# A change to a kernel

A Trainium2 kernel in raw Bass. Each change is traced through the code before it is run; then its result is given, and at the end why.

## The inputs

From the reference program:

~~~python
D_MODEL = 2048
BATCH = 1
SEQ = 512
DEPTH = 1
D_MIX = D_MODEL
GROUP_W = D_MIX // 4
S5_W = GROUP_W
S5_CH = 16
S5_GROUPS = S5_W // S5_CH
S5_STATE = 64
S5_DT_MIN = 1e-3
S5_DT_MAX = 1e-1
LRU_W = GROUP_W
LRU_HEADS = 8
LRU_HEAD_DIM = LRU_W // LRU_HEADS
LRU_C = 8.0
CONV_K = 4
RW_W = GROUP_W
RW_HEAD_DIM = 64
RW_HEADS = RW_W // RW_HEAD_DIM
RW_DECAY_LORA = 32
RW_AAA_LORA = 32
RW_GATE_LORA = 96
RW_COLS = 3 * RW_W + RW_DECAY_LORA + RW_AAA_LORA + RW_GATE_LORA
RW_LN_EPS = 64e-5
SSD_W = GROUP_W
SSD_HEAD_DIM = 64
SSD_HEADS = SSD_W // SSD_HEAD_DIM
SSD_GROUPS = 2
SSD_STATE = 128
SSD_CHUNK = 128
SSD_XBC = SSD_W + 2 * SSD_GROUPS * SSD_STATE
IN_COLS = S5_W + 2 * LRU_W + RW_COLS + SSD_W + SSD_XBC + SSD_HEADS
MOE_GROUPS = 8
MOE_PER_GROUP = 8
MOE_EXPERTS = MOE_GROUPS * MOE_PER_GROUP
MOE_TOPK = 2
MOE_DFF = 384
MOE_BLOCK = 128
NORM_EPS = 1e-6
kernel_name = 'hybrid_s5_rglru_rwkv7_ssd_hmoe'
~~~

The reference program's inputs, by name, type and shape:

~~~text
x: float32 [1, 512, 2048]
norm_mix: float32 [1, 2048]
w_in: float32 [1, 2048, 4776]
w_out: float32 [1, 2048, 2048]
s5_lambda_re: float32 [1, 32, 64]
s5_lambda_im: float32 [1, 32, 64]
s5_b_re: float32 [1, 32, 64, 16]
s5_b_im: float32 [1, 32, 64, 16]
s5_c_re: float32 [1, 32, 16, 64]
s5_c_im: float32 [1, 32, 16, 64]
s5_d: float32 [1, 512]
s5_log_dt: float32 [1, 32]
s5_w_glu: float32 [1, 512, 512]
s5_b_glu: float32 [1, 512]
s5_gain: float32 [1, 512]
lru_conv_w: float32 [1, 4, 512]
lru_conv_b: float32 [1, 512]
lru_wa: float32 [1, 8, 64, 64]
lru_ba: float32 [1, 512]
lru_wx: float32 [1, 8, 64, 64]
lru_bx: float32 [1, 512]
lru_a_param: float32 [1, 512]
lru_gain: float32 [1, 512]
rw_mu: float32 [1, 1696]
rw_w0: float32 [1, 512]
rw_w2: float32 [1, 32, 512]
rw_a0: float32 [1, 512]
rw_a2: float32 [1, 32, 512]
rw_g2: float32 [1, 96, 512]
rw_k_k: float32 [1, 512]
rw_k_a: float32 [1, 512]
rw_r_k: float32 [1, 8, 64]
rw_ln_w: float32 [1, 512]
rw_ln_b: float32 [1, 512]
ssd_conv_w: float32 [1, 4, 1024]
ssd_conv_b: float32 [1, 1024]
ssd_dt_bias: float32 [1, 8]
ssd_a_log: float32 [1, 8]
ssd_d: float32 [1, 8]
ssd_norm_w: float32 [1, 512]
norm_ffn: float32 [1, 2048]
moe_w_group: float32 [1, 2048, 8]
moe_b_group: float32 [1, 8]
moe_w_expert: float32 [1, 2048, 64]
moe_b_expert: float32 [1, 64]
moe_w1: float32 [1, 64, 2048, 384]
moe_w3: float32 [1, 64, 2048, 384]
moe_w2: float32 [1, 64, 384, 2048]
norm_final: float32 [2048]
~~~

## The kernel

This version passes the check below. Parts that the changes do not touch are left out, as marked.

~~~python
import itertools
from contextlib import ExitStack
import concourse.bass as bass
from concourse import mybir
P = 128
F32 = mybir.dt.float32
I32 = mybir.dt.int32
ALU = mybir.AluOpType
ACT = mybir.ActivationFunctionType
AX = mybir.AxisListType.X
T = 512
D = 2048
NC = D // P
NTT = T // P
# ... lines 15 to 23 left out
RC = 64
# ... lines 25 to 29 left out
NG, NPG, NE, FF = 8, 8, 64, 384
B = 64
GR = P // B
NJ = NC // GR
NQ = 4 // GR
DG = D // GR
JM = T // B
NBLK = NE + 2 * T // B
NROW = 4096
# ... lines 39 to 46 left out
class Steps:
    def __init__(self, eng, sem):
        self.eng, self.sem, self.n = eng, sem, 0
        self.last = None
    def do(self, ins):
        ins.then_inc(self.sem, 1)
        self.n += 1
        self.last = (self.sem, self.n)
    def tell(self, ins, sem, value):
        ins.then_inc(sem, 1)
        self.last = (sem, value)
    def settle(self):
        self.eng.wait_ge(*self.last)
# ... lines 60 to 76 left out
def build(nc, I, out):
    with ExitStack() as ctx:
        def sb(name, shape, dt=F32):
            return ctx.enter_context(nc.sbuf_tensor(name, shape, dt))
        def sem(name):
            return ctx.enter_context(nc.semaphore(name))
        big = sb("big", [P, 96, 512])
# ... lines 84 to 106 left out
        ident = sb("ident", [P, P])
# ... lines 108 to 113 left out
        st = sb("st", [P, 64])
# ... lines 115 to 125 left out
        ps = [ctx.enter_context(nc.psum_tensor(f"ps{i}", [P, 512], F32)) for i in range(8)]
# ... lines 127 to 140 left out
        BK_ = big[:, 78:86, :].rearrange("p a n -> p (a n)").rearrange("p (j c a t) -> p j c a t", j=WT, c=NRC, a=2)
# ... lines 142 to 182 left out
        def wide(i, n=4):
            return big[:, i:i + n, :].rearrange("p a n -> p (a n)")
# ... lines 185 to 196 left out
        yb = [wide(74 + 2 * k, 2)[:, 0:DG] for k in range(2)]
# ... lines 198 to 200 left out
        sil = [big[:, 92 + k, 256:256 + FC * B] for k in range(2)]
        rt = wide(84, 12)[:, 128:]
        x2d = nc.dram_tensor("x2_rows", (T, D), F32, kind="Internal").ap()
        yd = nc.dram_tensor("y_rows", (2 * T, D), F32, kind="Internal").ap()
        x2g = x2d.rearrange("t (g n) -> (t g) n", g=GR)
        ydg = yd.rearrange("t (g n) -> (t g) n", g=GR)
        def rv(i, *shape):
            n = 1
            for z in shape:
                n *= z
            v_ = rt[:, 320 * i:320 * i + n]
            names = "abc"[:len(shape)]
            return v_ if len(shape) == 1 else v_.rearrange("p (" + " ".join(names) + ") -> p " + " ".join(names),
                                                            **{k: z for k, z in zip(names, shape)})
        tokv = rt[:, 5700:5708]
        gcol = rt[:, 5720:5721]
        blockt = wide(82)[:, 0:2 * NTT * NBLK].rearrange("p (q b) -> p q b", b=NBLK)
        slot1 = rt[:, 4928:4928 + 2 * NTT * B].rearrange("p (q t) -> p q t", t=B)
# ... lines 219 to 228 stand in the diff
        gix, six = ([sb(f"{n}{k}", [P, 1], I32) for k in range(2)] for n in ("gix", "six"))
        fills, at = {}, {}
        def plan(name, bank):
# ... lines 232 to 288 left out
        plan("slots", 7)
# ... lines 290 to 302 left out
        assert total == 16 * PO
        X_PARTS = [16 * 9, 16 * 9, 16 * 8, 16 * 8]
        x2_in, ssx_ok, msx_ok, rsx_ok = (sem(n) for n in ("x2_in", "ssx_ok", "msx_ok", "rsx_ok"))
# ... lines 306 to 320 stand in the diff
        sconv_ok, silu_ok, z_ok = sem("sconv_ok"), sem("silu_ok"), sem("z_ok")
        xe_ok, seg_ok, segx_ok = (sem(n) for n in ("xe_ok", "seg_ok", "segx_ok"))
        ssq2_ok = sem("ssq2_ok")
# ... lines 324 to 332 left out
        x_io = [sem(f"x_io{i}") for i in range(NTT)]
# ... lines 334 to 361 left out
        for s, (c0, wd) in enumerate(slabs):
            parts = [(0, P), (P, P)] if wd == SW else [(0, LW + LA), (LW + LA, LG + SH)]
            for j, (c, w) in enumerate(parts):
# ... lines 365 to 367 left out
        proj_at = {d: n + 1 for n, (_, _, _, d) in enumerate(tiles)}
# ... lines 369 to 372 left out
        def flat(x):
            return x.rearrange("p h t -> p (h t)")
        xtp_ok = sem("xtp_ok")
# ... lines 376 to 386 stand in the diff
            if lv == 1:
                return [("pre", c0), ("pre", c0 + 1), ("t", c0, 0)]
            if lv:
                return [("t", c0, lv - 1), ("u", c0, lv - 1)]
            return [("t", c0 - 2, LEV - 1), ("u", c0 - 2, LEV - 1)] if c0 else [("prep", k) for k in range(3)]
        def params(eng, tab, dst, done):
            for name, (r, n) in tab.items():
                src = I[name]
# ... lines 395 to 397 left out
                eng.dma_start(dst[r:r + n, :], flat.rearrange("(r c) -> r c", c=P)).then_inc(done, 16)
        block = ctx.enter_context(nc.Block())
        @block.sync
        def _(sp):
            for i in range(NTT):
                sp.dma_start(xs[:, i, :], I["x"][0, P * i:P * (i + 1), :]).then_inc(x_io[i], 16)
            wv = I["w_in"][0].rearrange("(c p) n -> p c n", p=P)
            for s, (c0, wd) in enumerate(slabs):
# ... lines 406 to 408 left out
                if s == 5:
                    sp.wait_ge(g_tr, 8)
                    sp.dma_start(wglu, I["s5_w_glu"][0].rearrange("(k p) n -> p k n", p=P)).then_inc(wglu_in, 16)
                if s >= 2:
                    sp.wait_ge(proj_ok, max(n + 1 for n, t in enumerate(tiles) if t[0] == s - 2))
# ... lines 414 to 432 left out
            for m in range(4):
                sp.dma_start(xpart[m % 4], x_part(m, I["x"][0])).then_inc(x_io[m % 4], 16)
            for m in range(14):
# ... lines 436 to 440 left out
                sp.dma_start(x_part(m, x2d), xpart[m % 4]).then_inc(x_io[m % 4], 16)
                if m + 4 < 16:
                    sp.wait_ge(x_io[m % 4], 16 * (2 * (m // 4) + 3))
                    sp.dma_start(xpart[m % 4], x_part(m + 4, I["x"][0])).then_inc(x_io[m % 4], 16)
# ... lines 445 to 455 left out
            for j in range(4):
                sp.wait_ge(x_io[j], X_PARTS[j])
# ... lines 458 to 464 left out
            sp.dma_start(gffn[:].rearrange("p (g c) -> p g c", g=GR), I["norm_ffn"][0].rearrange("(g p c) -> p g c", g=GR, c=NJ)).then_inc(gain_in, 16)
            def load13(e, k, w):
                sp.dma_start(W13[k][w].rearrange("p (g c) f -> p g c f", g=GR),
                             I[("moe_w1", "moe_w3")[w]][0][e].rearrange("e (g p c) f -> p (e g) c f", g=GR, c=NJ)).then_inc((w1_in, w3_in)[w][k], 16)
            def load2(e, k):
                sp.dma_start(W2[k], I["moe_w2"][0][e].rearrange("e (p c) n -> p (e c) n", c=FC)).then_inc(w2_in[k], 16)
            load13(slice(0, 1), 0, 1)
            sp.wait_ge(padd_ok, 16)
            load13(slice(0, 1), 0, 0)
            b, n = at[("h2", 7)]
            sp.wait_ge(full[b], n + 1)
            sp.wait_ge(ssx_ok, 8)
            sp.wait_ge(spill01, 32)
            load2(slice(0, 1), 0)
            b, n = at[("out", 4 * NTT - 1)]
            sp.wait_ge(free[b], n + 1)
            load13(slice(1, 2), 1, 0)
            b, n = at[("h2", 4 * NTT - 1)]
            sp.wait_ge(full[b], n + 1)
            sp.wait_ge(ssx_ok, 4 * NTT)
            sp.wait_ge(spill, 32)
# ... lines 486 to 514 stand in the diff
            g.do(nc.gpsimd.memset(ident[:], 0.0))
            nc.gpsimd.memset(ones[:], 1.0)
            nc.gpsimd.memset(zero[:], 0.0)
# ... lines 518 to 524 left out
            nc.gpsimd.iota(tk[:, 0:FINE], pattern=[[1, FINE]], base=0, channel_multiplier=0,
                           allow_small_or_imprecise_dtypes=True)
            nc.gpsimd.iota(tk[:, FINE:], pattern=[[FINE, COARSE]], base=0, channel_multiplier=0,
# ... lines 528 to 532 left out
            nc.gpsimd.affine_select(out=ident[:], in_=ident[:], compare_op=ALU.not_equal, fill=1.0, base=0,
                                    pattern=[[-1, P]], channel_multiplier=1).then_inc(mask_ok, 1)
# ... lines 535 to 590 left out
            for c in range(NSC):
# ... lines 592 to 594 left out
                nc.gpsimd.tensor_tensor(ATRI[c % 2], sds[:, 3, SH * c:SH * c + SH].unsqueeze(2).to_broadcast([P, SH, P]),
                                        tri[:].unsqueeze(1).to_broadcast([P, SH, P]), ALU.mult).then_inc(atri_ok, 1)
            def out_add(m):
# ... lines 598 to 600 left out
                pool.wait_ge(x_io[m % 4], 16 * (2 * (m // 4) + 2))
# ... lines 602 to 612 left out
            nc.gpsimd.memset(big[:, 87, 0:256], 0.0).then_inc(uz_ok, 1)
            pool.wait_ge(moved_in, 32)
            for c0 in range(0, NRC, 2):
# ... lines 616 to 626 left out
                for lv in range(LEV):
                    for c in (c0, c0 + 1):
                        if lv == 0:
                            pool.wait_ge(am_ok, c + 1)
                        elif lv > 1:
# ... lines 632 to 637 left out
                for m in ends[where]:
                    out_add(m)
            pool.wait_ge(rwy_ok, WT)
# ... lines 641 to 646 stand in the diff
            nc.gpsimd.memset(rv(8, 320)[:, 64:128], 1.0)
            nc.gpsimd.iota(tokv.rearrange("p (k i) -> p k i", k=2), pattern=[[T, 2], [P, NTT]], base=1, channel_multiplier=1, **fl)
            nc.gpsimd.memset(rv(0, 320)[:, 8:9], 0.0).then_inc(ri_ok, 1)
            for k in range(2):
# ... lines 651 to 696 stand in the diff
            act.wait_ge(zero_ok, 1)
            params(act, PB, prmB, prmB_in)
            mu = I["rw_mu"]
            act.dma_start(prmB[MU_LORA:MU_LORA + 1, 0:LW + LA], mu[:, 3 * W:3 * W + LW + LA]).then_inc(prmB_in, 16)
            act.dma_start(prmB[MU_LORA + 1:MU_LORA + 2, 0:LG], mu[:, 3 * W + LW + LA:]).then_inc(prmB_in, 16)
            nc.scalar.activation(st[:, 40:41], epsb[:], ACT.Sqrt)
            for i in range(NTT):
                act.wait_ge(x_io[i], 16)
                if i:
                    act.wait_ge(ssq_ok, i)
                nc.scalar.activation(wide(88), xs[:, i, :], ACT.Square, accum_out=st[:, i:i + 1]).then_inc(ssq_ok, 1)
                act.wait_ge(ssq_ok, i + 1)
                nc.scalar.activation(st[:, 4 + i:5 + i], st[:, i:i + 1], ACT.Sqrt, bias=epsb[:], scale=1.0 / D).then_inc(rs_ok, 1)
            act.dma_start(ldt[:], I["s5_log_dt"][0].rearrange("(g u) -> g u", u=2)).then_inc(ldt_in, 16)
            act.dma_start(prmC[16:32, :], I["s5_lambda_re"][0].rearrange("(g u) n -> g (u n)", u=2)).then_inc(s5_in, 16)
            act.dma_start(prmC[32:48, :], I["s5_lambda_im"][0].rearrange("(g u) n -> g (u n)", u=2)).then_inc(s5_in, 16)
            for r, w in enumerate(("s5_b_re", "s5_b_im")):
                act.dma_start(rawB[:, r], I[w][0].rearrange("(g u) n h -> (u n) g h", u=2)).then_inc(s5_in, 16)
            for r, w in enumerate(("s5_c_re", "s5_c_im")):
                for u in range(2):
                    act.dma_start(dupC[:, r, :, u, :], I[w][0].rearrange("(q g) h n -> (g h) q n", q=WT)).then_inc(s5_in, 16)
            for k, w in enumerate(("ssd_dt_bias", "ssd_a_log", "ssd_d")):
                act.dma_start(cbc[:, k, :], I[w].to_broadcast([P, SH])).then_inc(cbc_in, 16)
            act.dma_start(loraW[0:LW, 0, :], I["rw_w2"][0]).then_inc(gates_in, 16)
            act.dma_start(loraW[LW:LW + LA, 0, :], I["rw_a2"][0]).then_inc(gates_in, 16)
            act.dma_start(loraW[0:LG, 1, :], I["rw_g2"][0]).then_inc(gates_in, 16)
# ... lines 723 to 908 left out
            def square(n):
# ... lines 910 to 912 left out
                if n > 1:
                    act.wait_ge(ssx_ok, n - 1)
                nc.scalar.activation(squares[:, n % 2, :], x2[i][:, 512 * ncol:512 * ncol + 512], ACT.Square,
                                     accum_out=st[:, 48 + n:49 + n]).then_inc(ssx_ok, 1)
# ... lines 917 to 923 left out
            def root(i):
                act.wait_ge(msx_ok, i + 1)
                nc.scalar.activation(st[:, 24 + i:25 + i], st[:, 20 + i:21 + i], ACT.Sqrt).then_inc(rsx_ok, 1)
            for n in range(4 * NTT):
# ... lines 928 to 930 left out
                if n == 0:
                    act.dma_start(rbias[:, 0:NG], I["moe_b_group"].to_broadcast([P, NG])).then_inc(cbc_in, 16)
                    act.dma_start(rbias[:, NG:], I["moe_b_expert"].to_broadcast([P, NE])).then_inc(cbc_in, 16)
# ... lines 934 to 939 left out
            act.wait_ge(re_ok, 1)
            nc.scalar.activation(rv(6, NTT, NG), rv(6, NTT, NG), ACT.Exp).then_inc(re_ok, 1)
            act.wait_ge(re_ok, 3)
# ... lines 943 to 949 stand in the diff
                nc.scalar.activation(uv[k][:, 0, :], ps[2][:, 0:FF], ACT.Copy, scale=scal[k][:, 1:2]).then_inc(u_ok, 1)
                act.wait_ge(xg_in[k], 16 * (r + 1))
                wait_y_out(act, r, k)
                nc.scalar.activation(yb[k], xg[k], ACT.Copy, scale=scal[k][:, 2:3]).then_inc(pre_ok[k], 1)
                act.wait_ge(hT_ok, 2 * r + k + 1)
# ... lines 955 to 968 stand in the diff
            v = Steps(dve, dve_s)
            dve.wait_ge(mask_ok, 1)
            def rms_diag(i):
                dve.wait_ge(rs_ok, i + 1)
                v.do(nc.vector.reciprocal(st[:, 8 + i:9 + i], st[:, 4 + i:5 + i]))
                v.settle()
                v.tell(nc.vector.tensor_scalar(rdiag[:, P * i:P * i + P], ident[:], st[:, 8 + i:9 + i], None, ALU.mult), setup_ok, i + 1)
# ... lines 976 to 1002 left out
            def op(out, a, b, o):
                v.do(nc.vector.tensor_tensor(out, a, b, o))
            def sc(out, a, s1, s2=None, o0=ALU.mult, o1=None):
                if s2 is None:
                    v.do(nc.vector.tensor_scalar(out, a, s1, None, o0))
                else:
                    v.do(nc.vector.tensor_scalar(out, a, s1, s2, o0, o1))
# ... lines 1010 to 1151 left out
            def conv_to(done, out, src, name, q, rows, at):
                col = (A if name == "lru" else Bc)
                v.do(nc.vector.tensor_scalar(out, src, col(name + "_conv_w", 3 * rows + q), col(name + "_conv_b", q), MUL, ADD))
                for sh in (1, 2, 3):
                    v.settle()
                    ins = nc.vector.scalar_tensor_tensor(out=out[:, sh:], in0=src[:, 0:T - sh],
# ... lines 1158 to 1269 left out
            for c in range(NSC):
# ... lines 1271 to 1274 left out
                for k in range(2):
                    src, done = got(("row", c, k))
                    for j in range(4):
                        ins = nc.vector.tensor_scalar(dm[:, 4 * k + j], src[:, P * j:P * j + P], sd[7][:, c, 4 * k + j:4 * k + j + 1], 0.0,
# ... lines 1279 to 1389 left out
            for a, x in enumerate((ra, K_)):
                for j in range(WT):
                    ins = nc.vector.tensor_tensor(BK_[:, j, :, a, :], *(y[:, j, :].rearrange("p (c t) -> p c t", t=RC) for y in (x, winv)), MUL)
# ... lines 1393 to 1478 left out
            def h2_stats(i):
                dve.wait_ge(ssx_ok, 4 * i + 4)
# ... lines 1481 to 1503 left out
            def first(idx, x, m, t):
# ... lines 1505 to 1512 left out
            dve.wait_ge(ri_ok, 1)
            L = rv(4, NTT, NG + NE)
            dve.wait_ge(rsx_ok, NTT)
            for i in range(NTT):
                ins = nc.vector.scalar_tensor_tensor(out=L[:, i], in0=src[:, (NG + NE) * i:(NG + NE) * (i + 1)], scalar=st[:, 24 + i:25 + i],
# ... lines 1518 to 1525 left out
            sm = [rt[:, 5600 + 4 * j:5604 + 4 * j] for j in range(12)]
# ... lines 1527 to 1531 left out
            dve.wait_ge(re_ok, 2)
# ... lines 1533 to 1544 left out
            first(i1, es, m1, t8)
            op(oh, i8, bc(i1, 8), ALU.is_equal)
# ... lines 1547 to 1551 left out
            first(i2, es, m2, t8)
            v.tell(nc.vector.tensor_tensor(gate[:, 1, :], m2, m1, SUB), re_ok, 3)
            v.do(nc.vector.scalar_tensor_tensor(out=e1, in0=gi, scalar=8.0, in1=i1, op0=MUL, op1=ADD))
            v.do(nc.vector.scalar_tensor_tensor(out=e2, in0=gi, scalar=8.0, in1=i2, op0=MUL, op1=ADD))
            v.settle()
            i64 = rv(1, NBLK)[:, 0:NE].unsqueeze(1).to_broadcast([P, NTT, NE])
# ... lines 1558 to 1564 stand in the diff
            v.do(nc.vector.reciprocal(gate[:, 0, :], gate[:, 0, :]))
            v.settle()
            op(gate[:, 0, :], gate[:, 0, :], gs, MUL)
# ... lines 1568 to 1571 left out
            nb, pend, pst = (rv(7, 320)[:, 32 + 64 * j:96 + 64 * j] for j in range(3))
            sc(nb, src[:, NTT * NE:NTT * NE + NE], 1.0, -0.5 * B - 0.5, ALU.max, ADD)
            v.settle()
            sc(nb, nb, 1.0 / B, MAGIC, MUL, ADD)
            v.settle()
            sc(nb, nb, -MAGIC, float(B), ADD, MUL)
            v.settle()
            v.do(nc.vector.tensor_tensor_scan(pend, rv(8, 320)[:, 64:128], nb, float(B * (NE - 1)), MUL, ADD))
            v.settle()
            op(pst, pend, nb, SUB)
# ... lines 1582 to 1586 left out
            both = rt[:, 3200:3840].rearrange("p (k n) -> p k n", k=2)[:, :, 0:NTT * NE]
            dest8, b8, s8 = (rt[:, 5648 + 8 * j:5656 + 8 * j] for j in range(3))
            v.do(nc.vector.scalar_tensor_tensor(out=dif, in0=rv(1, NBLK)[:, 0:NE], scalar=float(B), in1=pst, op0=MUL, op1=SUB))
            rank = src[:, 0:NTT * NE].rearrange("p (i e) -> p i e", i=NTT)
            op(place, rank, pst.unsqueeze(1).to_broadcast([P, NTT, NE]), ADD)
            v.settle()
            v.tell(nc.vector.scalar_tensor_tensor(out=fits, in0=rank, scalar=float(B), in1=dif.unsqueeze(1).to_broadcast([P, NTT, NE]),
# ... lines 1594 to 1597 left out
            op(both, both, place.rearrange("p i e -> p (i e)").unsqueeze(1).to_broadcast([P, 2, NTT * NE]), MUL)
            v.settle()
            red(dest8.rearrange("p (k i) -> p k i", k=2), both.rearrange("p k (i e) -> p k i e", e=NE), ADD)
            v.settle()
            sc(b8, dest8, 1.0 / B, 0.5 / B - 0.5, MUL, ADD)
            v.settle()
            sc(b8, b8, MAGIC, MAGIC, ADD, SUB)
# ... lines 1605 to 1614 stand in the diff
            sc(rv(3, 320)[:, 4:5], rv(3, 1), float(NE), None, ADD)
            v.settle()
            red(rv(3, 320)[:, 1:2], rv(9, NE), ADD)
            op(rv(3, 320)[:, 4:5], rv(3, 320)[:, 3:4], rv(3, 320)[:, 4:5], MUL)
            v.settle()
            sc(rv(3, 320)[:, 1:2], rv(3, 320)[:, 1:2], float(NE - 1), None, ALU.min)
# ... lines 1621 to 1631 stand in the diff
            v.settle()
            v.tell(nc.vector.scalar_tensor_tensor(out=row, in0=tab, scalar=float(GR), in1=none, op0=MUL, op1=ADD), *done)
            v.settle()
            op(wrap, wrap, row, ADD)
# ... lines 1636 to 1663 stand in the diff
                for h in range(2):
                    cs = slice(NJ // 2 * h, NJ // 2 * h + NJ // 2)
                    dve.wait_ge(xtp_ok, 4 * r + 2 * k + 1 + h)
                    nc.vector.tensor_tensor(xT[k][:, cs, :].rearrange("p c (g t) -> p c g t", g=GR),
                                            ps[h][:, 0:NJ * P // 2].rearrange("p (c g t) -> p c g t", c=NJ // 2, g=GR),
                                            g4[:, cs].unsqueeze(3).to_broadcast([P, NJ // 2, GR, B]), MUL).then_inc(xT_ok, 1)
            def block_(r, k, nr, nk):
# ... lines 1671 to 1677 stand in the diff
                dve.wait_ge(pre_ok[k], r + 1)
                for q in range(NQ):
                    cs = slice(512 * q, 512 * q + 512)
                    nc.vector.scalar_tensor_tensor(out=yb[k][:, cs], in0=ps[5 + q][:], scalar=scal[k][:, 0:1], in1=yb[k][:, cs],
                                                   op0=MUL, op1=ADD).then_inc(y_ok[k], 1)
# ... lines 1683 to 1704 stand in the diff
            pe.wait_ge(prmB_in, 16 * (len(PB) + 2))
            nc.tensor.transpose(ps[6][:, 128:256], prmB, ident[:]).then_inc(prm_tr, 1)
            for m in range(NTT * 4):
# ... lines 1708 to 1717 left out
            def s5_params():
                pe.wait_ge(prm_in, 16 * len(PA))
                nc.tensor.transpose(ps[6][:, 0:128], prmA, ident[:]).then_inc(prm_tr, 1)
                pe.wait_ge(setup_ok, LDT)
                pe.wait_ge(s5_in, 16 * 8)
                nc.tensor.transpose(ps[7][:, 0:48], prmC, ident[0:48, 0:48]).then_inc(prm_tr, 1)
# ... lines 1724 to 2112 left out
            x2_turn(4 * NTT - 1)
            logits(4 * NTT - 2)
            logits(4 * NTT - 1)
            def keep_busy(times):
# ... lines 2117 to 2123 stand in the diff
            for j in range(NTT):
                n = NTT - j
                last = nc.tensor.matmul(o[:, NE * (j + 1):NE * (NTT + 1)], ones[:], ohs[:, j:j + 1, :].to_broadcast([P, n, NE]),
# ... lines 2127 to 2143 stand in the diff
                    last = nc.tensor.matmul(o[B * g:B * g + B, 0:2 * NBLK], slot1[:, q, :], blockv[:, q].rearrange("p v b -> p (v b)"),
                                            start=(q == 0), stop=(q == 2 * NTT - 1))
            last.then_inc(done, 1)
# ... lines 2147 to 2153 stand in the diff
                    pe.wait_ge(xz_ok, k + 1)
                for h in range(2):
                    if not (first and k == 0):
                        pe.wait_ge(xT_ok, 4 * r + 2 * k - 1 + h)
                    pe.sem_inc(passed, 1)
                    for j in range(NJ // 2):
                        c = NJ // 2 * h + j
                        last = nc.tensor.transpose(ps[h][:, P * j:P * j + P], xg[k].rearrange("t (p c) -> t c p", c=NJ)[:, c], ident[:])
                    last.then_inc(xtp_ok, 1)
            def up(r, k, first):
                pe.wait_ge(xT_ok, 4 * r + 2 * k + 2)
                for w in range(2):
                    pe.wait_ge((w1_in, w3_in)[w][k], 16 * (r + 1))
                    if not (first and k == 0):
                        pe.wait_ge((u_ok, v_ok)[w], 2 * r + k)
                    for j in range(NJ):
                        for g in range(GR):
                            last = nc.tensor.matmul(ps[2 + w][B * g:B * g + B, 0:FF], xT[k][:, j, B * g:B * g + B], W13[k][w][:, NJ * g + j, :],
                                                    start=(j == 0), stop=(j == NJ - 1))
                    last.then_inc(up_ok, 1)
            def gather_hidden(r, k, first):
# ... lines 2175 to 2178 left out
                for w in range(2):
                    for m in range(FC):
                        o = ps[4][:, B * (FC * w + m):B * (FC * w + m) + B]
                        last = nc.tensor.matmul(o, uv[k][:, w, :].rearrange("p (t c) -> p c t", c=FC)[:, m], stacked[:], start=True, stop=True)
                last.then_inc(hT_ok, 1)
            def down(r, k, first):
                pe.wait_ge(hid_ok, 2 * r + k + 1)
                pe.wait_ge(w2_in[k], 16 * (r + 1))
                if k == 1:
                    pe.wait_ge(y_ok[0], NQ * r + NQ)
                elif not first:
                    pe.wait_ge(y_ok[1], NQ * r)
                for m in range(FC):
                    for q in range(NQ):
                        for g in range(GR):
                            n = NQ * g + q
# ... lines 2195 to 2215 stand in the diff
    from concourse import mybir as _mybir
    from concourse.bass_utils import run_bass_kernel_spmd as _run
    nc = _bacc.Bacc("TRN2", target_bir_lowering=False, num_devices=1)
# ... lines 2219 to 2228 left out
~~~

## The check

Each version is built for the chip and then run in the instruction-level simulator with its race detector on. The run must end, and the outputs must be finite and agree with the reference within bounds. A version can fail by a data race, a semaphore race, a deadlock, NaN or inf, wrong values, a read of memory that it has not written, or a refusal by the build. The simulator fills memory that was never written with NaN and refuses most reads of bytes that still belong to an earlier tile.

## Change 1, to the kernel above

~~~diff
--- before.py
+++ after.py
@@ -219,10 +219,13 @@
         block1 = rt[:, 1280:1280 + 2 * NTT * NBLK].rearrange("p (q b) -> p q b", b=NBLK)
         blockv = wide(74)[:, 0:4 * NTT * NBLK].rearrange("p (q v b) -> p q v b", v=2, b=NBLK)
         gate = sb("gate", [P, 2, NTT])
-        slots = sb("slots", [P, 3 * (NBLK + 2)])
+        slots = sb("slots", [P, 3 * NBLK])
+        LAST = NBLK - 2
+        LAST_ORDER = [NQ * g + q for q in range(NQ) for g in range(GR)]
+        ptok, picks = big[:, 61, :], big[:, 60, :]
         scal = [sb(f"scal{k}", [P, 3]) for k in range(2)]
-        idxg = sb("idxg", [P, NBLK + 2], I32)
-        idxs = sb("idxs", [P, NBLK + 2], I32)
+        idxg = sb("idxg", [P, NBLK], I32)
+        idxs = sb("idxs", [P, NBLK], I32)
         stacked = sb("stacked", [P, B])
         gffn = sb("gffn", [P, NC])
         rowi = sb("rowi", [1, P + 2], I32)
@@ -306,15 +309,16 @@
         padd_ok, spill01, wrg_ok = sem("padd_ok"), sem("spill01"), sem("wrg_ok")
         wo_in = [sem("wo0_in"), sem("wo1_in")]
         gain_in, wr_in, spill, x2b_in = sem("gain_in"), sem("wr_in"), sem("spill"), sem("x2b_in")
-        ri_ok, re_ok, oh_ok, bl_ok, rowi_ok = (sem(n) for n in ("ri_ok", "re_ok", "oh_ok", "bl_ok", "rowi_ok"))
+        ri_ok, re_ok, rowi_ok = (sem(n) for n in ("ri_ok", "re_ok", "rowi_ok"))
         tabf_ok, idx_ok = sem("tabf_ok"), sem("idx_ok")
         w1_in, w3_in, w2_in, xg_in, y_out = ([sem(f"{n}{k}") for k in range(2)] for n in ("w1_in", "w3_in", "w2_in", "xg_in", "y_out"))
         gcp_ok, y_ok, sc_ok, pre_ok = ([sem(f"{n}{k}") for k in range(2)] for n in ("gcp_ok", "y_ok", "sc_ok", "pre_ok"))
         xT_ok, up_ok, down_ok, sil_ok, hid_ok, xz_ok = (
             sem(n) for n in ("xT_ok", "up_ok", "down_ok", "sil_ok", "hid_ok", "xz_ok"))
         u_ok, v_ok, hT_ok = sem("u_ok"), sem("v_ok"), sem("hT_ok")
-        fin_ok, fss_ok, frs_ok, fsum_ok, out_ok = (
-            sem(n) for n in ("fin_ok", "fss_ok", "frs_ok", "fsum_ok", "out_ok"))
+        fin_ok, fss_ok, frs_ok, fsum_ok, fps_ok, out_ok = (
+            sem(n) for n in ("fin_ok", "fss_ok", "frs_ok", "fsum_ok", "fps_ok", "out_ok"))
+        fms_ok = sem("fms_ok")
         full = [sem(f"bank{i}_full") for i in range(8)]
         free = [sem(f"bank{i}_free") for i in range(8)]
         cbc_in, dtv_ok, dte_ok = sem("cbc_in"), sem("dtv_ok"), sem("dte_ok")
@@ -376,11 +380,13 @@
         passed = sem("passed")
         rbias = rt[:, 5760:5760 + NG + NE]
         def wait_y_out(eng, r, k):
-            if not isinstance(r, int) or r > 0:
-                eng.wait_ge(y_out[k], 16 * r)
+            if k == 1:
+                eng.wait_ge(y_out[1], 16 * (r + 1))
+            elif not isinstance(r, int) or r > 0:
+                eng.wait_ge(y_out[0], 16 * r)
         def fbuf(i, j):
             return wide(((62, 66), (70, 24), (28, 32), (36, 40))[i][j])
-        gfin = wide(0)
+        gfin = wide(44)
         def OC(c, lv):
             return LEV * (c - c % 2) + 2 * lv + c % 2 + 1
         def stretches(c0, lv):
@@ -486,29 +492,42 @@
             load13(slice(1, 2), 1, 1)
             load2(slice(1, 2), 1)
             sp.wait_ge(rowi_ok, 1)
-            npairs = sp.value_load(rowi[0:1, P:P + 1], min_val=1, max_val=NBLK // 2)
-            def load(r, k):
-                e = sp.value_load(rowi[0:1, bass.ds(2 * r + k, 1)], min_val=0, max_val=NE - 1)
+            nlast = sp.value_load(rowi[0:1, P:P + 1], min_val=NE // 2 - 1, max_val=NBLK // 2 - 1)
+            before_last = sp.value_load(rowi[0:1, P + 1:P + 2], min_val=NE // 2 - 2, max_val=NBLK // 2 - 2)
+            def load(ups, downs, k, block):
+                if isinstance(block, int):
+                    of = slice(block, block + 1)
+                else:
+                    of = bass.ds(sp.value_load(rowi[0:1, bass.ds(block, 1)], min_val=0, max_val=NE - 1), 1)
                 for w in range(2):
-                    sp.wait_ge(up_ok, 4 * r + 2 * k - 3 + w)
-                    load13(bass.ds(e, 1), k, w)
-                sp.wait_ge(down_ok, 2 * r + k - 1)
-                load2(bass.ds(e, 1), k)
-            with sp.Fori(1, NBLK // 2) as r:
-                with sp.If(r < npairs):
-                    load(r, 0)
-                    load(r, 1)
-            sp.wait_ge(up_ok, npairs * 4)
-            sp.dma_start(gfin, I["norm_final"].rearrange("(a d) -> a d", a=1).to_broadcast([P, D])).then_inc(gain_in, 16)
-            sp.wait_ge(y_out[0], npairs * 16)
-            sp.wait_ge(y_out[1], npairs * 16)
+                    sp.wait_ge(up_ok, ups + (2 * k + w))
+                    load13(of, k, w)
+                sp.wait_ge(down_ok, downs + k)
+                load2(of, k)
+            with sp.Fori(1, NE // 2 - 1) as r:
+                for k in range(2):
+                    load(4 * r - 3, 2 * r - 1, k, 2 * r + k)
+            with sp.Fori(NE // 2 - 1, NBLK // 2 - 1) as r:
+                with sp.If(r < nlast):
+                    for k in range(2):
+                        load(4 * r - 3, 2 * r - 1, k, 2 * r + k + 2)
+            for k in range(2):
+                load(4 * before_last + 1, 2 * before_last + 1, k, NE - 2 + k)
+            sp.wait_ge(up_ok, nlast * 4 + 2)
+            sp.sem_inc(passed, 1)
+            for k in range(2):
+                sp.wait_ge(y_out[k], nlast * 16 + 16)
+                sp.sem_inc(passed, 1)
             for i in range(NTT):
                 for k in range(2):
                     sp.dma_start(fbuf(i, k), yd[T * k + P * i:T * k + P * i + P, :]).then_inc(x_io[i], 16)
+                if i == 1:
+                    sp.dma_start(gfin, I["norm_final"].rearrange("(a d) -> a d", a=1).to_broadcast([P, D])).then_inc(gain_in, 16)
             for i in range(NTT):
-                sp.wait_ge(fin_ok, i + 1)
-                sp.dma_start(out[0, P * i:P * i + P, :], fbuf(i, 0)).then_inc(out_ok, 16)
-            sp.wait_ge(out_ok, 16 * NTT)
+                for h in range(2):
+                    sp.wait_ge(fin_ok, 2 * i + h + 1)
+                    sp.dma_start(out[0, P * i:P * i + P, D // 2 * h:D // 2 * h + D // 2], fbuf(i, 1)[:, D // 2 * h:D // 2 * h + D // 2]).then_inc(out_ok, 16)
+            sp.wait_ge(out_ok, 32 * NTT)
         @block.gpsimd
         def _(pool):
             g = Steps(pool, pool_s)
@@ -641,6 +660,8 @@
             fl = dict(allow_small_or_imprecise_dtypes=True)
             nc.gpsimd.iota(rv(0, 8), pattern=[[1, 8]], base=0, channel_multiplier=0, **fl)
             nc.gpsimd.iota(rv(1, NBLK), pattern=[[1, NBLK]], base=0, channel_multiplier=0, **fl)
+            for a, n, base in ((0, NE - 2, 0), (NE - 2, NBLK - NE, NE), (LAST, 2, NE - 2)):
+                nc.gpsimd.iota(rv(2, NBLK)[:, a:a + n], pattern=[[1, n]], base=base, channel_multiplier=0, **fl)
             nc.gpsimd.iota(rv(3, 1), pattern=[[0, 1]], base=-NE, channel_multiplier=1, **fl)
             nc.gpsimd.iota(rv(3, 320)[:, 5:6], pattern=[[0, 1]], base=-B, channel_multiplier=B, **fl)
             nc.gpsimd.iota(rv(0, 320)[:, 16:24], pattern=[[1, 8]], base=8, channel_multiplier=0, **fl)
@@ -651,46 +672,54 @@
                 nc.gpsimd.memset(xg[k], 0.0).then_inc(xz_ok, 1)
             pool.wait_ge(spill01, 32)
             pool.wait_ge(spill, 32)
+            pool.wait_ge(ssx_ok, 4 * NTT)
+            nc.gpsimd.iota(ptok, pattern=[[GR, T]], base=GR, channel_multiplier=0, **fl).then_inc(ri_ok, 1)
             pool.wait_ge(xz_ok, 2)
             pool.wait_ge(idx_ok, 1)
-            def gather(r, k, first):
-                if not first:
-                    pool.wait_ge(xtp_ok, 4 * (r - 1) + 2 * k + 2)
+            def gather(r, k, col, before=None):
+                if not isinstance(r, int):
+                    pool.wait_ge(xtp_ok, 4 * before + 2 * k + 2)
                     pool.sem_inc(passed, 1)
                     pool.wait_ge(pre_ok[k], r)
                     pool.sem_inc(passed, 1)
-                nc.gpsimd.tensor_copy(gix[k][:], idxg[:, bass.ds(2 * r + k, 1)]).then_inc(gcp_ok[k], 1)
-                pool.wait_ge(gcp_ok[k], 1 if first else 2 * r)
+                nc.gpsimd.tensor_copy(gix[k][:], idxg[:, bass.ds(col, 1)]).then_inc(gcp_ok[k], 1)
+                pool.wait_ge(gcp_ok[k], 1 if isinstance(r, int) else 2 * r)
                 pool.sem_inc(passed, 1)
                 nc.gpsimd.indirect_dma_start(xg[k], None, x2g, bass.IndirectOffsetOnAxis(ap=gix[k][:, 0:1], axis=0),
                                              bounds_check=T * GR - 1, oob_is_err=False).then_inc(xg_in[k], 16)
-            def scalars(r, k):
-                nc.gpsimd.tensor_copy(scal[k][:], slots[:, bass.ds(6 * r + 3 * k, 3)]).then_inc(sc_ok[k], 1)
-            def scatter(r, k):
+            def scalars(k, col):
+                nc.gpsimd.tensor_copy(scal[k][:], slots[:, bass.ds(3 * col, 3)]).then_inc(sc_ok[k], 1)
+            def scatter(r, k, col, after):
                 pool.wait_ge(y_ok[k], NQ * r + NQ)
                 pool.sem_inc(passed, 1)
-                scalars(r + 1, k)
-                nc.gpsimd.tensor_copy(six[k][:], idxs[:, bass.ds(2 * r + k, 1)]).then_inc(gcp_ok[k], 1)
-                pool.wait_ge(gcp_ok[k], 2 * r + 3)
+                if after is not None:
+                    scalars(k, after)
+                nc.gpsimd.tensor_copy(six[k][:], idxs[:, bass.ds(col, 1)]).then_inc(gcp_ok[k], 1)
+                pool.wait_ge(gcp_ok[k], 2 * r + 2 if after is None else 2 * r + 3)
                 pool.sem_inc(passed, 1)
                 nc.gpsimd.indirect_dma_start(ydg, bass.IndirectOffsetOnAxis(ap=six[k][:, 0:1], axis=0), yb[k], None,
                                              bounds_check=2 * T * GR - 1, oob_is_err=False).then_inc(y_out[k], 16)
-            gather(0, 0, True)
-            gather(0, 1, True)
-            pool.wait_ge(idx_ok, 2)
+            for k in range(2):
+                gather(0, k, k)
             pool.wait_ge(rowi_ok, 1)
             pool.wait_ge(idx_ok, 3)
             for k in range(2):
-                scalars(0, k)
-            npairs = pool.value_load(rowi[0:1, P:P + 1], min_val=1, max_val=NBLK // 2)
-            def pair(r):
-                for k in range(2):
-                    gather(r + 1, k, False)
-                    scatter(r, k)
-            pair(0)
-            with pool.Fori(1, NBLK // 2) as r:
-                with pool.If(r < npairs):
-                    pair(r)
+                scalars(k, k)
+            nc.gpsimd.memset(yb[1], 0.0).then_inc(xz_ok, 1)
+            pool.wait_ge(xz_ok, 3)
+            nc.gpsimd.indirect_dma_start(ydg, bass.IndirectOffsetOnAxis(ap=idxs[:, NBLK - 1:NBLK], axis=0), yb[1], None,
+                                         bounds_check=2 * T * GR - 1, oob_is_err=False).then_inc(y_out[1], 16)
+            nlast = pool.value_load(rowi[0:1, P:P + 1], min_val=NE // 2 - 1, max_val=NBLK // 2 - 1)
+            before_last = pool.value_load(rowi[0:1, P + 1:P + 2], min_val=NE // 2 - 2, max_val=NBLK // 2 - 2)
+            with pool.Fori(1, NBLK // 2 - 1) as r:
+                with pool.If(r < nlast):
+                    for k in range(2):
+                        gather(r, k, 2 * r + k, r - 1)
+                        scatter(r - 1, k, 2 * r + k - 2, 2 * r + k)
+            for k in range(2):
+                gather(nlast, k, LAST + k, before_last)
+                scatter(before_last, k, 2 * before_last + k, LAST + k)
+            scatter(nlast, 0, LAST, None)
         @block.scalar
         def _(act):
             a = Steps(act, act_s)
@@ -943,7 +972,7 @@
             nc.scalar.activation(gate[:, 1, :], gate[:, 1, :], ACT.Exp).then_inc(re_ok, 1)
             act.wait_ge(idx_ok, 1)
             act.wait_ge(rowi_ok, 1)
-            npairs = act.value_load(rowi[0:1, P:P + 1], min_val=1, max_val=NBLK // 2)
+            nlast = act.value_load(rowi[0:1, P:P + 1], min_val=NE // 2 - 1, max_val=NBLK // 2 - 1)
             def block_(r, k):
                 act.wait_ge(up_ok, 4 * r + 2 * k + 1)
                 act.wait_ge(sc_ok[k], r + 1)
@@ -955,14 +984,18 @@
                 nc.scalar.activation(sil[k], ps[4][:, 0:FC * B], ACT.Silu).then_inc(sil_ok, 1)
             block_(0, 0)
             block_(0, 1)
-            with act.Fori(1, NBLK // 2) as r:
-                with act.If(r < npairs):
+            with act.Fori(1, NBLK // 2 - 1) as r:
+                with act.If(r < nlast):
                     block_(r, 0)
                     block_(r, 1)
+            block_(nlast, 0)
+            block_(nlast, 1)
             for i in range(NTT):
-                act.wait_ge(fsum_ok, i + 1)
-                nc.scalar.activation(fbuf(i, 1), fbuf(i, 0), ACT.Square, accum_out=st[:, 32 + i:33 + i]).then_inc(fss_ok, 1)
-                act.wait_ge(fss_ok, i + 1)
+                for h in range(2):
+                    act.wait_ge(fsum_ok, 4 * i + 3 + h)
+                    nc.scalar.activation(fbuf(i, 0)[:, D // 2 * h:D // 2 * h + D // 2], fbuf(i, 1)[:, D // 2 * h:D // 2 * h + D // 2], ACT.Square,
+                                         accum_out=st[:, 48 + 2 * i + h:49 + 2 * i + h]).then_inc(fss_ok, 1)
+                act.wait_ge(fms_ok, i + 1)
                 nc.scalar.activation(st[:, 36 + i:37 + i], st[:, 32 + i:33 + i], ACT.Sqrt, bias=epsb[:], scale=1.0 / D).then_inc(frs_ok, 1)
         @block.vector
         def _(dve):
@@ -1558,7 +1591,7 @@
             op(rv(10, NTT, NE), i64, bc(e1, NE), ALU.is_equal)
             op(rv(11, NTT, NE), i64, bc(e2, NE), ALU.is_equal)
             v.settle()
-            v.tell(nc.vector.tensor_tensor(rv(12, NTT, NE), rv(10, NTT, NE), rv(11, NTT, NE), ADD), oh_ok, 1)
+            v.tell(nc.vector.tensor_tensor(rv(12, NTT, NE), rv(10, NTT, NE), rv(11, NTT, NE), ADD), tabf_ok, 1)
             dve.wait_ge(re_ok, 4)
             sc(gate[:, 0, :], gate[:, 1, :], 1.0, None, ADD)
             v.settle()
@@ -1605,10 +1638,10 @@
             v.settle()
             v.do(nc.vector.scalar_tensor_tensor(out=s8, in0=b8, scalar=-float(B), in1=dest8, op0=MUL, op1=ADD))
             slotv = slots[:].rearrange("p (b v) -> p b v", v=3)
-            op(block1, rv(1, NBLK).unsqueeze(1).to_broadcast([P, 2 * NTT, NBLK]), b8.unsqueeze(2).to_broadcast([P, 2 * NTT, NBLK]), ALU.is_equal)
+            op(block1, rv(2, NBLK).unsqueeze(1).to_broadcast([P, 2 * NTT, NBLK]), b8.unsqueeze(2).to_broadcast([P, 2 * NTT, NBLK]), ALU.is_equal)
             v.settle()
             op(slot1, rv(1, NBLK)[:, 0:B].unsqueeze(1).to_broadcast([P, 2 * NTT, B]), s8.unsqueeze(2).to_broadcast([P, 2 * NTT, B]), ALU.is_equal)
-            v.tell(nc.vector.tensor_tensor(blockt, block1, tokv.unsqueeze(2).to_broadcast([P, 2 * NTT, NBLK]), MUL), tabf_ok, 1)
+            v.tell(nc.vector.tensor_tensor(blockt, block1, tokv.unsqueeze(2).to_broadcast([P, 2 * NTT, NBLK]), MUL), tabf_ok, 2)
             v.settle()
             sc(rv(9, NE), pend, rv(3, 320)[:, 5:6], None, ALU.is_le)
             sc(rv(3, 320)[:, 3:4], rv(3, 1), 0.0, None, ALU.is_lt)
@@ -1621,11 +1654,10 @@
             v.settle()
             op(rv(3, 320)[:, 1:2], rv(3, 320)[:, 1:2], rv(3, 320)[:, 4:5], ADD)
             v.settle()
-            v.tell(nc.vector.tensor_copy(rv(3, 320)[:, 2:3], rv(3, 320)[:, 1:2]), bl_ok, 1)
+            v.tell(nc.vector.tensor_copy(rv(3, 320)[:, 2:3], rv(3, 320)[:, 1:2]), tabf_ok, 3)
             src, done = got("tab")
             v.settle()
             tab, none, row, wrap = src[:, 0:NBLK], rt[:, 2560:2560 + NBLK], rt[:, 320:320 + NBLK], rt[:, 640:640 + NBLK]
-            v.do(nc.vector.memset(idxg[:, NBLK:NBLK + 2], NROW * GR))
             sc(none, tab, 0.0, float(NROW * GR), ALU.is_equal, MUL)
             sc(wrap, tab, T + 0.5, -float(T * GR), ALU.is_gt, MUL)
             sc(slotv[:, 0:NBLK, 2], tab, T + 0.5, None, ALU.is_lt)
@@ -1636,28 +1668,30 @@
             v.settle()
             v.tell(nc.vector.tensor_scalar(idxg[:, 0:NBLK], wrap, gcol, None, ADD), idx_ok, 1)
             v.tell(nc.vector.tensor_scalar(idxs[:, 0:NBLK], row, gcol, None, ADD), idx_ok, 2)
-            v.do(nc.vector.memset(slotv[:, NBLK:, :], 0.0))
+            dve.wait_ge(ri_ok, 2)
+            sc(picks, ptok, wrap[:, NBLK - 1:NBLK], None, ALU.is_equal)
             op(blockv[:, :, 0, :], block1, gate[:].rearrange("p k i -> p (k i)").unsqueeze(2).to_broadcast([P, 2 * NTT, NBLK]), MUL)
             for k in range(2):
                 ins = nc.vector.tensor_tensor(blockv[:, NTT * k:NTT * k + NTT, 1, :], block1[:, NTT * k:NTT * k + NTT, :],
                                               st[:, 24:24 + NTT].unsqueeze(2).to_broadcast([P, NTT, NBLK]), MUL)
                 if k == 0:
                     v.do(ins)
-            v.tell(ins, tabf_ok, 2)
+            v.tell(ins, tabf_ok, 4)
             v.settle()
             src, done = got("row")
             v.do(nc.vector.tensor_copy(rowi[0:1, 0:P], src[0:1, 0:P]))
             v.settle()
             v.tell(nc.vector.tensor_copy(misc[:, 6:7], misc[:, 7:8]), *done)
-            sc(sm[11][0:1, 0:1], pend[0:1, NE - 1:NE], 0.5 / B, 0.75, MUL, ADD)
+            sc(sm[11][0:1, 0:1], pend[0:1, NE - 1:NE], 0.5 / B, -0.25, MUL, ADD)
             v.settle()
             sc(sm[11][0:1, 1:2], sm[11][0:1, 0:1], MAGIC, MAGIC, ADD, SUB)
             v.settle()
-            v.tell(nc.vector.tensor_copy(rowi[0:1, P:P + 1], sm[11][0:1, 1:2]), rowi_ok, 1)
+            v.do(nc.vector.tensor_copy(rowi[0:1, P:P + 1], sm[11][0:1, 1:2]))
+            v.tell(nc.vector.tensor_scalar(rowi[0:1, P + 1:P + 2], sm[11][0:1, 1:2], -1.0, None, ADD), rowi_ok, 1)
             src, done = got("slots")
             v.tell(nc.vector.tensor_copy(slotv[:, 0:NBLK, 0:2], src[:, 0:2 * NBLK].rearrange("p (v b) -> p b v", v=2)), idx_ok, 3)
             dve.wait_ge(rowi_ok, 1)
-            npairs = dve.value_load(rowi[0:1, P:P + 1], min_val=1, max_val=NBLK // 2)
+            nlast = dve.value_load(rowi[0:1, P:P + 1], min_val=NE // 2 - 1, max_val=NBLK // 2 - 1)
             dve.wait_ge(gain_in, 16)
             g4 = gffn[:].rearrange("p (g j) -> p j g", g=GR)
             def columns(r, k):
@@ -1671,7 +1705,8 @@
                 dve.wait_ge(up_ok, 4 * r + 2 * k + 2)
                 dve.wait_ge(sc_ok[k], r + 1)
                 nc.vector.tensor_scalar(uv[k][:, 1, :], ps[3][:, 0:FF], scal[k][:, 1:2], None, MUL).then_inc(v_ok, 1)
-                columns(nr, nk)
+                if nr is not None:
+                    columns(nr, nk)
                 dve.wait_ge(sil_ok, 2 * r + k + 1)
                 nc.vector.tensor_tensor(hid[k].rearrange("p c t -> p (c t)"), sil[k], ps[4][:, FC * B:2 * FC * B], MUL).then_inc(hid_ok, 1)
                 dve.wait_ge(down_ok, 2 * r + k + 1)
@@ -1683,22 +1718,36 @@
             columns(0, 0)
             block_(0, 0, 0, 1)
             block_(0, 1, 1, 0)
-            with dve.Fori(1, NBLK // 2) as r:
-                with dve.If(r < npairs):
+            with dve.Fori(1, NBLK // 2 - 1) as r:
+                with dve.If(r < nlast):
                     block_(r, 0, r, 1)
                     block_(r, 1, r + 1, 0)
+            block_(nlast, 0, nlast, 1)
+            block_(nlast, 1, None, None)
             dve.wait_ge(gain_in, 32)
+            def last_sum(i):
+                dve.wait_ge(x_io[i], 32 + X_PARTS[i])
+                for j, c in enumerate(LAST_ORDER):
+                    y1 = fbuf(i, 1)[:, 512 * c:512 * c + 512]
+                    dve.wait_ge(fps_ok, 4 * i + j + 1)
+                    v.tell(nc.vector.tensor_tensor(y1, y1, ps[4 * (i % 2) + c][:], ADD), fsum_ok, 4 * i + j + 1)
+            def last_scale(i):
+                dve.wait_ge(frs_ok, i + 1)
+                v.do(nc.vector.reciprocal(st[:, 40 + i:41 + i], st[:, 36 + i:37 + i]))
+                v.settle()
+                for h in range(2):
+                    x = fbuf(i, 1)[:, D // 2 * h:D // 2 * h + D // 2]
+                    v.tell(nc.vector.scalar_tensor_tensor(out=x, in0=x, scalar=st[:, 40 + i:41 + i], in1=gfin[:, D // 2 * h:D // 2 * h + D // 2],
+                                                          op0=MUL, op1=MUL), fin_ok, 2 * i + h + 1)
+            def last_mean(i):
+                dve.wait_ge(fss_ok, 2 * i + 2)
+                v.tell(nc.vector.tensor_tensor(st[:, 32 + i:33 + i], st[:, 48 + 2 * i:49 + 2 * i], st[:, 49 + 2 * i:50 + 2 * i], ADD), fms_ok, i + 1)
             for i in range(NTT + 1):
                 if i < NTT:
-                    dve.wait_ge(x_io[i], 32 + X_PARTS[i])
-                    v.settle()
-                    v.tell(nc.vector.tensor_tensor(fbuf(i, 0), fbuf(i, 0), fbuf(i, 1), ADD), fsum_ok, i + 1)
+                    last_sum(i)
                 if i:
-                    dve.wait_ge(frs_ok, i)
-                    xf = fbuf(i - 1, 0)
-                    v.do(nc.vector.reciprocal(st[:, 39 + i:40 + i], st[:, 35 + i:36 + i]))
-                    v.settle()
-                    v.tell(nc.vector.scalar_tensor_tensor(out=xf, in0=xf, scalar=st[:, 39 + i:40 + i], in1=gfin, op0=MUL, op1=MUL), fin_ok, i)
+                    last_mean(i - 1)
+                    last_scale(i - 1)
         @block.tensor
         def _(pe):
             pe.wait_ge(mask_ok, 1)
@@ -2117,7 +2166,7 @@
                 for _ in range(times):
                     nc.tensor.matmul(ps[5][:, 0:P], ones[:], ones[:], start=True, stop=True)
             keep_busy(24)
-            pe.wait_ge(oh_ok, 1)
+            pe.wait_ge(tabf_ok, 1)
             o, done = fill("cum")
             ohs = rv(12, NTT, NE)
             nc.tensor.matmul(o[:, 0:NTT * NE], tris[:], ohs.rearrange("p i e -> p (i e)"), start=True, stop=False, skip_group_check=True)
@@ -2127,17 +2176,17 @@
                                         start=False, stop=(j == NTT - 1), skip_group_check=True)
             last.then_inc(done, 1)
             keep_busy(24)
-            pe.wait_ge(tabf_ok, 1)
+            pe.wait_ge(tabf_ok, 2)
             o, done = fill("tab")
             for q in range(2 * NTT):
                 for g in range(GR):
                     last = nc.tensor.matmul(o[B * g:B * g + B, 0:NBLK], slot1[:, q, :], blockt[:, q, :],
                                             start=(q == 0), stop=(q == 2 * NTT - 1))
             last.then_inc(done, 1)
-            pe.wait_ge(bl_ok, 1)
+            pe.wait_ge(tabf_ok, 3)
             o, done = fill("row")
             nc.tensor.matmul(o[0:1, 0:P], rv(3, 320)[:, 2:3], ident[:], start=True, stop=True).then_inc(done, 1)
-            pe.wait_ge(tabf_ok, 2)
+            pe.wait_ge(tabf_ok, 4)
             o, done = fill("slots")
             for q in range(2 * NTT):
                 for g in range(GR):
@@ -2147,7 +2196,7 @@
             keep_busy(16)
             pe.wait_ge(idx_ok, 1)
             pe.wait_ge(rowi_ok, 1)
-            npairs = pe.value_load(rowi[0:1, P:P + 1], min_val=1, max_val=NBLK // 2)
+            nlast = pe.value_load(rowi[0:1, P:P + 1], min_val=NE // 2 - 1, max_val=NBLK // 2 - 1)
             def turn(r, k, first):
                 pe.wait_ge(xg_in[k], 16 * (r + 1))
                 if first:
@@ -2195,21 +2244,40 @@
                             last = nc.tensor.matmul(ps[5 + q][B * g:B * g + B, :], hid[k][:, m, :], W2[k][:, m, 512 * n:512 * n + 512],
                                                     start=(m == 0), stop=(m == FC - 1))
                 last.then_inc(down_ok, 1)
-            def pair(r, first):
+            def pair(r, first, more=True):
                 up(r, 0, first)
                 turn(r, 1, first)
                 gather_hidden(r, 0, first)
                 down(r, 0, first)
                 up(r, 1, first)
-                turn(r + 1, 0, False)
+                if more:
+                    turn(r + 1, 0, False)
                 gather_hidden(r, 1, first)
                 down(r, 1, first)
             turn(0, 0, True)
             keep_busy(8)
             pair(0, True)
-            with pe.Fori(1, NBLK // 2) as r:
-                with pe.If(r < npairs):
+            with pe.Fori(1, NBLK // 2 - 1) as r:
+                with pe.If(r < nlast):
                     pair(r, False)
+            pair(nlast, False, False)
+            def first_choices(i, c):
+                nc.tensor.matmul(ps[4 * (i % 2) + c][:], ident[:], fbuf(i, 0)[:, 512 * c:512 * c + 512], start=True, stop=False, skip_group_check=True)
+            def last_block(i):
+                for q in range(NQ):
+                    for g in range(GR):
+                        c = NQ * g + q
+                        nc.tensor.matmul(ps[4 * (i % 2) + c][:], picks[B * g:B * g + B, P * i:P * i + P], yb[1][B * g:B * g + B, 512 * q:512 * q + 512],
+                                         start=False, stop=True, skip_group_check=True).then_inc(fps_ok, 1)
+            for i in range(NTT):
+                pe.wait_ge(x_io[i], 32 + X_PARTS[i])
+                for j, c in enumerate(LAST_ORDER):
+                    if i > 1:
+                        pe.wait_ge(fsum_ok, 4 * (i - 2) + j + 1)
+                    first_choices(i, c)
+                if i == 0:
+                    pe.wait_ge(y_ok[1], NQ * nlast + NQ)
+                last_block(i)
 def kernel(**inputs):
     import numpy as _np
     import concourse.bacc as _bacc
~~~

### Trace

1. Hunks, in order.
 - Tables: `slots`, `idxg`, `idxs` shrink to 80 columns. `ptok` and `picks` take `big` slots 61 and 60, and `LAST`=78.
 - Semaphores: `oh_ok` and `bl_ok` fold into `tabf_ok` (1 to 4). `fps_ok` and `fms_ok` are new.
 - `wait_y_out`: 16 more for k=1. `gfin` moves to slots 44-47.
 - Sync: loads follow a new block order, the last pair is outside the loop, and the final loads wait for less.
 - Pool: iotas into `rv(2)` and `ptok`, a zero scatter from `yb[1]`, and a reordered gather/scatter loop.
 - Scalar, Vector, PE loops: last pair peeled. The final sum goes through PSUM in 512-column chunks.

2. Constants: NBLK = 64+1024/64 = 80, GR=2, NQ=2, DG=1024, FC·2 sections unchanged. `nb` is B·(ceil(max(count, 1)/64)−1), and `pend` starts at 63·64, so `pend[NE-1]/B` = 63+X for X extra blocks, with X ≤ 15 for 1024 picks. `0.5 / B, -0.25` gives 31.25→31 at X=0, 31.75→32 at X=1, and 38.75→39 at X=15. The declared bounds 31..39 and 30..38 hold.

3. Does the column order agree with the weight order? `rv(2)` is 0..61, then 64..79, then 62, 63. Sync loads blocks 2r+k for r=1..30, then 2r+k+2 for r=31..38 (r=31: 64, 65, at columns 62, 63), then constants 62 and 63, at columns 78, 79. `rowi` is indexed by block number. With X=15 the loop ends at r=38, columns 76, 77 (blocks 78, 79). They agree.

4. Who owns `rv(2)`? It is rt[640:720], the same bytes as `wrap`. The `block1` operation reads it and is settled before `sc(wrap, tab, ...)` writes. Pool writes the iotas before the `ri_ok` increment that Vector awaits. The tensors named in the left-out routing lines cannot be checked for a use of rt[640:960].

5. `tabf_ok`: Vector alone raises it, in the order one-hots, `blockt`, block row, `blockv`. PE waits 1, 2, 3, 4 in that order, and each `tell` carries its count. No wait can be met by a foreign increment.

6. `rowi[P+1]` is written by the operation that raises `rowi_ok`, and the copy into column P precedes it on the same engine. All readers wait `rowi_ok`.

7. Pool counts. `gcp_ok[k]`: first gather 1; r=1 gather 2 (wait 2r=2), scatter(0) 3 (wait 3); r general 2r then 2r+1; last gather 2·nlast; `scatter(before_last)` 2·nlast+1; `scatter(nlast, 0, LAST, None)` 2·nlast+2, matching `2 * r + 2`. `sc_ok[k]` starts at 1 and reaches nlast+1, which the last block needs. Loop columns stay at or below 77; fixed ones are 78, 79, inside 80.

8. Zero scatter: could the memset of `yb[1]` trample `blockv`? `blockv` is 1280 floats from slot 74, so it reaches 256 columns into slot 76, where `yb[1]` begins. Pool first waits `idx_ok` 3, which Vector raises after `got("slots")`, so PE has finished reading. The DMA waits `xz_ok` 3. Scalar overwrites `yb[1]` only after `y_out[1]` reaches 16·(r+1): 16 for the zero scatter plus 16r. Closed.

9. `y_out` at the end: k=0 gets nlast+1 scatters; k=1 gets the zero scatter plus nlast. Both total 16·nlast+16, as Sync waits. Block 63's rows are zero in `yd`, so every row is written and finite.

10. Final sum contents. Table entries are token+1 (+512), `wrap` is 2·(t+1), and `ptok` is 2i+2, so `picks` is 1 exactly at the slot's token. Empty slots carry 16-bit-scale sentinels 8192, beyond 1024. `yb[1]` partition 64g+slot, chunk q, is column chunk c=2g+q; `last_block` uses the same c. Empty slots hold finite data times zero.

11. `picks` bytes: Pool waits `ssx_ok` 16 before writing `ptok`; Vector waits `ri_ok` 2 before `picks`, and `wrap` is settled. PE's read follows its own wait for `tabf_ok` 4. The declaration of `squares` and the weight layout are left out, so slots 60, 61 being free later is not shown. Two 12-slot weight sets ending before 62 are consistent with it, and that is all that can be said.

12. Early final loads: Sync waits up(nlast,0) and the last `y_out[0]`, so up(nlast,0) and down(nlast,0) are done. Still live are, among others, W13[1], W2[1], `yb[1]`. `fbuf` 24-43 and 62-73 plus `gfin` 44-47 make exactly 24+12 slots, the size of one W13 pair and one W2. This fits buffer 0, though the declaration is left out.

13. PSUM reuse. First trip i=0 writes banks 0-3. Banks 0, 1 were read under `xT_ok` 4·nlast+4, awaited by up(nlast,1). Banks 2, 3 were read before `hid_ok` 2·nlast+2, awaited by down. Trip i=1 writes 4-7 after the `y_ok[1]` wait, so banks 5, 6 are evacuated and 4 was consumed before `hid_ok`. Trips 2, 3 wait `fsum_ok` 4(i−2)+j+1 per bank, in LAST_ORDER 0, 2, 1, 3.

14. Accumulation: the identity matmul starts each bank and one K=64 matmul adds. The Trainium skill's PSUM page says a first matmul clears the bank's bits, and each chunk has its own bank, so no group clears another. Matmuls complete in program order by its TensorE page.

15. Does Scalar's scratch write into `fbuf(i, 0)` race PE's read? All four identity matmuls of i precede `fps_ok` 4i+1; Scalar waits `fsum_ok` 4i+3+h, behind that. After 3 sums, chunks 0, 2, 1 are done, which covers half 0. `last_scale` follows `frs_ok`, which follows both squares through `fms_ok`.

16. Deadlock? Scalar's `fms_ok` 1 comes after `last_sum(1)`, which needs PE trip 1 only; trip 2 needs `fsum_ok` of trip 0. Output count 8·16=128 equals 32·NTT. Weight counts reach 16·(nlast+1).

17. Forecast: no printed line fails. The riskiest access is PE's reading of `picks` and `yb[1]`; `tabf_ok` 4 and `y_ok[1]` at 2·nlast+2 close it. The residue is the unseen layout of slots 44-47, 60, 61 and rt[640:720]. A pass is expected.

Verdict before the run: it passes the check (chance of passing: 80 in 100).

### Result

The version passed the check. It also gave the right result on a Trainium2 chip.

## Why change 1 passed

A near version failed with a data race:

~~~text
RaceCondition: Single-core race (core 0)
WRITE(big) without proper synchronization with prior op WRITE(big) which is Activation instruction #362, but this WRITE is only synchronized with Activation instructions through #358.
Prior Instruction I-1773 : ACT Activation wait:S[ssx_ok]>=14 out=[dt.float32@big_set+31232:[[49152, 128], [1, 512]], dt.float32@st_set+63:[[64, 128], [1, 1]]] in=[dt.float32@big_set+11776:[[49152, 128], [1, 512]], 0, 1, 0] func=ActivationFunctionType.Square  update:S[ssx_ok]++1
Current Instruction I-891 :  PL Iota wait:S[spill]>=32 out=[dt.float32@big_set+31232:[[49152, 128], [1, 512]]] pattern=[[2, 512]] base=2 channel_multiplier=0  update:S[ri_ok]++1
~~~

From that version to this one (the hunks that bear on the fault; 5 others are left out):

~~~diff
--- before.py
+++ after.py
@@ -672,10 +673,11 @@
             pool.wait_ge(spill01, 32)
             pool.wait_ge(spill, 32)
+            pool.wait_ge(ssx_ok, 4 * NTT)
             nc.gpsimd.iota(ptok, pattern=[[GR, T]], base=GR, channel_multiplier=0, **fl).then_inc(ri_ok, 1)
             pool.wait_ge(xz_ok, 2)
             pool.wait_ge(idx_ok, 1)
-            def gather(r, k, col):
+            def gather(r, k, col, before=None):
                 if not isinstance(r, int):
-                    pool.wait_ge(xtp_ok, 4 * (r - 1) + 2 * k + 2)
+                    pool.wait_ge(xtp_ok, 4 * before + 2 * k + 2)
                     pool.sem_inc(passed, 1)
                     pool.wait_ge(pre_ok[k], r)
~~~

The riskiest new write is Pool's iota into `ptok`, `big` slot 61. Slot 61 starts at 61·512 = 31232, the address in the message. The prior writer there is the Square that accumulates into `st` column 63 = 48+15, so n=15: `squares[:, n % 2, :]` with n=15 selects the second scratch half, and its printed wait `ssx_ok` >= 14 is n−1.

The near version ran the iota directly after its waits on `spill01` and `spill`, with no `ssx_ok` wait there. The message says that the iota was synchronized with Activation instructions only through #358, while the last Square is #362. Nothing ordered the two writes of slot 61.

This version adds `pool.wait_ge(ssx_ok, 4 * NTT)` directly before the iota. Sixteen Squares raise `ssx_ok` once each, so 16 is reached only when n=15 has completed. The other half, which by the same layout is slot 60, takes `picks`: Vector writes it after `dve.wait_ge(ri_ok, 2)`, which the iota raises, and `h2_stats` also waits up to `ssx_ok` 16.

The deciding rule comes from the message and the code: a slot reused by another engine needs a wait that covers its last writer. The Trainium skill's architecture page agrees that engines run independently and need a semaphore between them.

The trace in hindsight. Step 11 decided it: it cites the `ssx_ok` 16 wait before `ptok`, the line the near version lacked. It did not show that `squares` occupies slots 60 and 61, since that declaration is left out; the message's address settles slot 61. Step 17 ranked PE's read of `picks` and `yb[1]` as riskiest, and put those slots only in its residue.

One detail is false: step 1 has `slots` shrink to 80 columns, but `3 * NBLK` is 240, three for each of 80 blocks; nothing later rests on it. Recounts agree: `gcp_ok[0]` ends at 2·nlast+2 and `gcp_ok[1]` at 2·nlast+1, both `y_out` at 16·nlast+16, outputs at 128.

Steps 4, 11 and 12 rest partly on left-out layouts; "Two 12-slot weight sets" is a guess. Step 13's banks 2 and 3 follow from printed lines: Scalar reads `ps[2]` before the Silu that raises `sil_ok`, and Vector reads `ps[3]` before the multiply that waits for `sil_ok` and raises `hid_ok`. The pass shows no fault there in the run, and the chip run gave the right result.

To carry over. When a new buffer is laid over scratch that another engine used, find that scratch's last write and check that the new writer waits for that write's own completion count, or for a later one that covers it, rather than for a semaphore that covers only earlier instructions.
